# A change to a kernel

A Trainium2 kernel in raw Bass. Each change is traced through the code before it is run; then its result is given, and at the end why.

## The inputs

From the reference program:

~~~python
D_MODEL = 1024
BATCH = 1
SEQ = 1024
DEPTH = 1
D_MIX = D_MODEL
D_SGU = D_MIX // 2
SGU_GROUPS = 4
SGU_GROUP_DIM = D_SGU // SGU_GROUPS
CHUNK = 128
N_HEADS = 8
HEAD_DIM = (D_MIX - D_SGU) // N_HEADS
N_KV_HEADS = 2
GQA_GROUP = N_HEADS // N_KV_HEADS
ROT_DIM = HEAD_DIM // 4
ROPE_THETA = 500000.0
IDX_HEADS = 8
IDX_DIM = 64
TOPK_MAX = 256
Q_BLOCK = 128
D_FF = 4 * D_MODEL
EPS = 1e-6
COL_SIZES = (D_SGU, D_SGU,
             N_HEADS * HEAD_DIM,
             N_KV_HEADS * HEAD_DIM,
             N_KV_HEADS * HEAD_DIM,
             IDX_HEADS * IDX_DIM,
             IDX_DIM,
             IDX_HEADS)
D_IN = sum(COL_SIZES)
_first_inputs = first_inputs
_narrow_inputs = first_inputs
RWKV_WIDTH = D_MODEL // 2
RWKV_HEAD = 64
RWKV_HEADS = RWKV_WIDTH // RWKV_HEAD
DECAY_LORA = 64
AAA_LORA = 64
GATE_LORA = 128
LNX_EPS = 64e-5
DECAY_SCALE = math.exp(-0.5)
SSM_WIDTH = D_MODEL // 2
SSM_GROUP = 16
SSM_GROUPS = SSM_WIDTH // SSM_GROUP
SSM_STATE = 64
def setup_inputs(seed=0):
    out = dict(first_inputs(seed))
    for name, value in second_inputs(seed + 1).items():
        if name != "x":
            out[name + "_2"] = value
    return out
def setup_inputs(seed=0):
    import zlib
    import numpy as np
    out = dict(_drawn_inputs(seed))
    spreads = {}
    factors = {}
    for name, (base, spread) in spreads.items():
        noise = np.random.default_rng([zlib.crc32(name.encode()), seed]).standard_normal(out[name].shape)
        drawn = base * np.exp(spread * noise) if base else spread * noise
        out[name] = __import__('jax').numpy.asarray(drawn.astype(out[name].dtype))
    for name, factor in factors.items():
        out[name] = (out[name] * factor).astype(out[name].dtype)
    return out
~~~

## The kernel

This version passes the check below. Parts that the changes do not touch are left out, as marked.

~~~python
from contextlib import ExitStack, nullcontext
import numpy as np
import concourse.bass as bass
from concourse import mybir
P = 128
S = 1024
D = 1024
HALF = 512
KT = D // P
NT = S // P
D_SGU = 512
HEADS = 8
HD = 64
TOPK = 256
# ... lines 15 to 61 left out
        self.sem = nc.alloc_semaphore(name) if ctx is None else ctx.enter_context(nc.semaphore(name))
# ... lines 63 to 66 left out
    def __init__(self, of, base, every=1):
        self.sem, self.of, self.base, self.every = of.sem, of, base, every
    def at(self, count):
        return self.of.n + self.base + self.every * count
class Core:
    def __init__(self, nc, ctx, dram):
        self.nc, self.ctx, self.dram = nc, ctx, dram
        self.names, self.shared, self.passing = {}, {}, None
        self.ring_order, self.ring_turn = [], 0
        self.psum = ctx.enter_context(nc.psum_tensor("psum", [P, 8, HALF], F32))
# ... lines 77 to 99 left out
        self.dve_done = self.flag("dve_done")
        self.pool_done = self.flag("pool_done")
# ... lines 102 to 104 left out
    def sbuf(self, ctx, name, shape, dt=F32):
        n = self.names[name] = self.names.get(name, 0) + 1
        return ctx.enter_context(self.nc.sbuf_tensor(name if n == 1 else f"{name}_{n}", shape, dt))
# ... lines 108 to 116 left out
    def shared_flag(self, name):
        if name not in self.shared:
            self.shared[name] = Signal(self.nc, self.ctx, name)
        return self.shared[name]
# ... lines 121 to 125 left out
    def stay_busy(self, pe, bank, times):
        for _ in range(times):
            pe.matmul(self.psum[:, bank, 0:P], self.const("ident"), self.const("ident"), start=True, stop=True)
# ... lines 129 to 135 left out
    def const(self, name):
        at, n = CONST_AT[name]
        return self.consts[:, at:at + n]
class Chain:
    def __init__(self, eng, of):
        self.eng, self.of, self.n = eng, of, of.n
    def step(self, ins):
        ins.then_inc(self.of.sem, 1)
        self.n += 1
        return self.n
    def wait(self, n=None):
# ... lines 147 to 151 left out
    sem, value = chain
# ... lines 153 to 169 left out
def rms_norm(nc, K, ctx, src, tiles, out, gain, bias=None, add=None, size=None, eps="eps",
             side=None, store=None):
# ... lines 172 to 277 left out
def opening(nc, K, x, of, cos, sin, room, w_val):
    LATER = 2 * KT
    FIRST_BY_PE, ALTERNATE = KT + 1, 3
    psum = K.psum
    with ExitStack() as ctx:
# ... lines 283 to 297 left out
        _, after = K.turn_of_ring()
# ... lines 299 to 308 left out
        with nc.Block(no_gpsimd_drain=True) as block:
# ... lines 310 to 368 left out
            def _(dve):
                c = Chain(dve, K.dve_done)
                def add_slab(i):
# ... lines 372 to 377 left out
                    else:
                        dve.wait_ge(slab_added.sem, i)
                        ins = dve.scalar_tensor_tensor(out=to, in0=w, scalar=silu_c[:, k:k + 1], in1=to,
# ... lines 381 to 387 left out
                c(dve.tensor_scalar(turns[:, P:2 * P], K.const("rope_swap"), 1.0, None, op0=ALU.mult, op1=ALU.add,
                                    accum_out=other_sign[:]))
# ... lines 390 to 419 left out
            def _(act):
# ... lines 421 to 438 left out
                act.wait_ge(K.dve_done.sem, at["angle"])
                act.activation(cos[:], sin[:], ACT.Abs).then_inc(K.act_done.sem, 1)
                act.wait_ge(K.act_done.sem, act0 + 2)
                act.activation(cos[:], cos[:], ACT.Sin, scale=-1.0, bias=quarter[:]).then_inc(K.act_done.sem, 1)
                act.activation(sin[:], sin[:], ACT.Sin).then_inc(K.act_done.sem, 1)
# ... lines 444 to 455 left out
SCORED = [7, 6, 5, 4, 3, 2]
SIGNED = 2
HALF_ULP = 2.0 ** -24 * (1 + 2.0 ** -20)
def score_at(b):
    return P * (b * (b + 1) // 2)
# ... lines 461 to 473 left out
def rotate_and_score(nc, K, x, parts, rot, cos, sin, packed, partner, score, val, w_idx, w_val, bits):
# ... lines 475 to 477 left out
    psum = K.psum
    used0, loaded0 = K.slab_used.n + RING, [f.n for f in K.slab_loaded]
    ahead, after = K.turn_of_ring()
# ... lines 481 to 485 left out
    with ExitStack() as ctx:
# ... lines 487 to 514 left out
        with nc.Block(no_gpsimd_drain=True) as block:
# ... lines 516 to 547 left out
            def _(pe):
# ... lines 549 to 562 left out
                pe.wait_ge(K.shared_flag("w_val_landed").sem, K.shared_flag("w_val_landed").n)
# ... lines 564 to 591 left out
            def _(act):
# ... lines 593 to 609 left out
                for t in range(N):
# ... lines 611 to 616 left out
                    act.activation(rot[:, t, :], two(2 * (t % 2)), ACT.Copy).then_inc(K.acc_free.sem, 1)
# ... lines 618 to 620 left out
            def _(pool):
# ... lines 622 to 629 left out
                def unpack(g):
                    pool.wait_ge(rotated, g + 1)
                    for n, t in enumerate(GROUPS[g]):
                        for h in range(2):
                            at = 2 * TURN * n + h * TURN
                            pool.dma_start(rot[h * HD:h * HD + TURN, t, :], packed[at:at + TURN, :]).then_inc(unpacked.sem, 16)
# ... lines 636 to 648 left out
                pool.memset(score[:, 0:score_at(2)], 0.0).then_inc(causal_done, 1)
# ... lines 650 to 654 left out
                pool.wait_ge(causal_done, 3 + len(SCORED))
            @block.vector
            def _(dve):
# ... lines 658 to 661 left out
                def rotate(g):
# ... lines 663 to 665 left out
                    dve.stream_shuffle(other[rows], packed[rows, :], PARTNER).then_inc(swapped, 1)
                    dve.wait_ge(swapped, g + 1)
                    dve.tensor_tensor(out=packed[rows, :], in0=packed[rows, :], in1=cos[rows, :], op=ALU.mult).then_inc(times_cos, 1)
                    dve.tensor_tensor(out=other[rows], in0=other[rows], in1=sin[rows, :], op=ALU.mult).then_inc(times_sin, 1)
                    dve.wait_ge(times_cos, g + 1)
                    dve.wait_ge(times_sin, g + 1)
                    dve.tensor_tensor(out=packed[rows, :], in0=packed[rows, :], in1=other[rows], op=ALU.subtract).then_inc(rotated, 1)
# ... lines 673 to 677 left out
                def add_mod(q):
# ... lines 679 to 689 left out
                    else:
                        dve.wait_ge(mod_added.sem, mod_added.n + q)
                        ins = dve.scalar_tensor_tensor(out=to, in0=slab, scalar=weight, in1=to, op0=ALU.mult,
                                                       op1=ALU.add)
                    ins.then_inc(mod_added.sem, 1)
                def add_head(i):
# ... lines 696 to 703 left out
                    else:
                        dve.wait_ge(score_added, i)
                        ins = dve.scalar_tensor_tensor(out=to, in0=relu(i), scalar=w, in1=to, op0=ALU.mult, op1=ALU.add)
# ... lines 707 to 736 left out
    K.tile_split.n += KT
    for t in range(N):
# ... lines 739 to 746 stand in the diff
    NARROW, FOLDS = TILES - 1, 3
    UNFOLDED = (0, 10, 11, 12, 13, 14, 15, 20, 21, 22, 26, 29)
    folded = [i for i in range(31) if i not in UNFOLDED]
    LEFT = (SCORED[NARROW] + 1) * P >> (FOLDS - 1)
    ours, theirs = slice(SIGNED, TILES), slice(0, SIGNED)
    slabs = 2 * RING
    ahead, after = K.turn_of_ring()
    assert ahead
    with ExitStack() as ctx:
# ... lines 756 to 762 left out
        power = K.sbuf(ctx, "minus_half", [P, 1])
        above = K.sbuf(ctx, "above", [P, 2, S], mybir.dt.uint8)
# ... lines 765 to 771 stand in the diff
        bias = K.sbuf(ctx, "b_spatial", [P, 4, P])
        ms = K.sbuf(ctx, "mean_squares", [P, NT, 4])
        marks = K.sbuf(ctx, "marks", [P, (SCORED[NARROW] + 1) * P])[:]
        partner = K.sbuf(ctx, "rot_partners", [P, S])
        mixed = [rot[:, 2 + m // 2, m % 2 * HALF:(m % 2 + 1) * HALF] for m in range(4)] * 2
        mixed[6:8] = [merged[:, 4, m * HALF:(m + 1) * HALF] for m in range(2)]
        gated_squares = [rot[:, o, :] for o in GATED_SQUARES]
        gated_squared = K.sq_ready
        scrap = mixed[0]
        used0, loaded0, load0 = K.slab_used.n, [f.n for f in K.slab_loaded], K.load_done.n
        pool0, pe0 = K.pool_done.n, K.pe_done.n
        mod_made = K.shared_flag("mod_added")
        (slab_rounded, slab_split, token_ready, token_gelued, gate_gelued, squared, mean_made, power_set, inverted, normed, mask_made,
         mix_ready, mix_biased, test_made, signs_counted, narrow_folded, rows_packed, rotated) = (K.flag(n).sem for n in (
# ... lines 786 to 791 left out
        with nc.Block(no_gpsimd_drain=True) as block:
            @block.sync
            def _(sp):
                sp.dma_start(w[:], K.dram["w_spatial"]).then_inc(K.load_done.sem, 16)
                sp.dma_start(bias[:], K.dram["b_spatial"].broadcast_to([P, 4, P])).then_inc(K.load_done.sem, 16)
                sp.wait_ge(K.shared_flag("rot_unpacked").sem, K.shared_flag("rot_unpacked").n)
                for n, t in enumerate(LAST_ROTATED):
                    for h in range(2):
                        at, of = (2 * n + h) * TURN, h * HD
                        sp.dma_start(packed[at:at + TURN, :], rot[of:of + TURN, t, :]).then_inc(rows_packed, 16)
# ... lines 802 to 810 left out
                for n, t in enumerate(LAST_ROTATED):
                    for h in range(2):
                        at = (2 * n + h) * TURN
                        sp.dma_start(rot[h * HD:h * HD + TURN, t, :], packed[at:at + TURN, :]).then_inc(unpacked.sem, 16)
            @block.tensor
            def _(pe):
# ... lines 817 to 855 left out
                def mix(g):
# ... lines 857 to 860 left out
                    for h in range(2):
                        for q in range(4):
# ... lines 863 to 868 stand in the diff
                for n in range(4):
                    for k in range(4):
# ... lines 871 to 882 left out
                mix(0)
                gate(2)
# ... lines 885 to 899 stand in the diff
                    act.wait_ge(K.slab_used.sem, used0 + RING + RING + t + 1)
                    act.wait_ge(K.pe_done.sem, pe0 + 1)
                    act.activation(zu[:, t, :], K.psum[:, 2 * t:2 * t + 2, :].rearrange("p b f -> p (b f)"),
                                   ACT.Gelu_apprx_tanh).then_inc(gate_gelued, 1)
                def square(n):
# ... lines 905 to 907 left out
                    for g in range(4):
                        ins = act.activation(scrap[:, g * P:(g + 1) * P], zv[:, n, g * P:(g + 1) * P], ACT.Square,
                                             accum_out=ms[:, n, g:g + 1])
# ... lines 911 to 924 left out
                def count_signs(i):
                    act.wait_ge(test_made, i + 1)
                    for j in range(SIGNED):
                        b = SCORED[j]
                        if i:
                            act.wait_ge(signs_counted, SIGNED * (i - 1) + j + 1)
# ... lines 931 to 942 stand in the diff
                        gelu(n)
                    if i in SQUARES:
                        square(SQUARES[i])
                    if i in ROUNDED:
# ... lines 947 to 955 stand in the diff
                    b, before = SCORED[NARROW], FOLDS * folded.index(i)
                    pool.wait_ge(test_made, i + 1)
                    pool.tensor_scalar(marks, score[:, score_at(b):score_at(b + 1)], test[:, NARROW:NARROW + 1].bitcast(F32),
                                       None, op0=ALU.is_ge).then_inc(narrow_folded, 1)
# ... lines 960 to 988 left out
                def rotate_last(part):
                    rows, other = packed[turned_rows, :], partner[turned_rows, :]
                    if part == 0:
                        pool.wait_ge(rows_packed, 6 * 16 * len(LAST_ROTATED))
                        ins = pool.tensor_tensor(out=rows, in0=rows, in1=cos[turned_rows, :], op=ALU.mult)
                    elif part == 1:
                        ins = pool.tensor_tensor(out=other, in0=other, in1=sin[turned_rows, :], op=ALU.mult)
                    else:
                        pool.wait_ge(rotated, 2)
                        ins = pool.tensor_tensor(out=rows, in0=rows, in1=other, op=ALU.subtract)
                    ins.then_inc(rotated, 1)
                def gated(m):
                    g, h = m // 2, m % 2
                    pool.wait_ge(mix_biased, m + 1)
                    pool.tensor_tensor(out=zu[:, g, h * HALF:(h + 1) * HALF], in0=mixed[m],
                                       in1=zu[:, g, h * HALF:(h + 1) * HALF], op=ALU.mult).then_inc(K.pool_done.sem, 1)
# ... lines 1005 to 1009 left out
                for i in range(31):
                    if i in folded:
                        fold_narrow(i)
                    else:
                        pool.wait_ge(test_made, i + 1)
# ... lines 1015 to 1022 left out
                    for n in SCALED.get(i, ()):
                        scale(n)
                    for t in REST.get(i, ()):
# ... lines 1026 to 1032 stand in the diff
            def _(dve):
                c = Chain(dve, K.dve_done)
                def add_bias(m):
                    g = m // 2
                    dve.wait_ge(mix_ready, m + 1)
                    if m in (4, 5):
                        dve.wait_ge(K.pool_done.sem, pool0 + m - 3)
                    dve.scalar_tensor_tensor(
# ... lines 1041 to 1043 left out
                        .then_inc(mix_biased, 1)
# ... lines 1045 to 1048 left out
                def count_above(j, limit, op=ALU.is_ge):
                    if counted[j % 2]:
                        c.wait(counted[j % 2])
                    counted[j % 2] = c.step(dve.tensor_scalar(
                        above[:, j % 2, 0:(SCORED[j] + 1) * P], keys(j), limit, None, op0=op, op1=ALU.add,
                        accum_out=count[:, j:j + 1]))
                    return counted[j % 2]
# ... lines 1056 to 1059 left out
                def count_folded(i):
                    dve.wait_ge(narrow_folded, FOLDS * (folded.index(i) + 1))
                    c.wait(counted[NARROW % 2])
                    counted[NARROW % 2] = c.step(dve.tensor_scalar(
                        above[:, NARROW % 2, 0:LEFT], marks[:, 0:LEFT], 1.0, None, op0=ALU.mult, op1=ALU.add,
                        accum_out=count[:, NARROW:NARROW + 1]))
# ... lines 1066 to 1075 left out
                def add_mod_bias():
# ... lines 1077 to 1081 left out
                    for first, gain in ((16, "g_post_mix"), (40, "g_post_ffn")):
                        ins = dve.tensor_tensor(out=K.mod[:, first:first + 8], in0=K.mod[:, first:first + 8],
# ... lines 1084 to 1106 left out
                c.wait(next_test(theirs, 30, tested))
                dve.sem_inc(test_made, 1)
                for i in range(31):
# ... lines 1110 to 1116 left out
                    taken = c.step(dve.scalar_tensor_tensor(out=take[:, ours], in0=count[:, ours], scalar=TOPK - 0.5,
                                                            in1=below[:, ours], op0=ALU.is_ge, op1=ALU.not_equal))
                    dve.wait_ge(signs_counted, SIGNED * (i + 1))
                    theirs_taken = c.step(dve.tensor_tensor(out=take[:, theirs], in0=count[:, theirs], in1=most[:],
                                                            op=ALU.is_le))
                    added = add_bit(ours, bit, taken)
                    theirs_added = add_bit(theirs, bit, theirs_taken)
                    if bit:
                        tested = next_test(ours, bit - 1, added)
                        next_test(theirs, bit - 1, theirs_added)
# ... lines 1127 to 1142 stand in the diff
    K.load_done.n += 32
    unpacked.n += 32 * len(LAST_ROTATED)
    K.pool_done.n += 6
    K.pe_done.n += 1
    K.sq_ready.n += len(GATED_SQUARES)
    mod_made.n += 1
# ... lines 1149 to 1155 stand in the diff
    steps = [(b, u) for b in order for u in range(HEADS)]
    pairs = len(steps) // 2
    EVICT, DIVIDE, SQUARE, MEAN, SCALE, STORE = 18, 19, 19, 20, 21, 23
    BY_TOKEN, TURN_Y, VALUES_FROM = 9, 11, 5
    banks = [(i, half) for i, (b, _) in enumerate(steps) for half in range(1 if b < 4 else 2)]
    bank_of = {step: n for n, step in enumerate(banks)}
    last_bank = [max(n for n, (of, _) in enumerate(banks) if of == i) for i in range(len(steps))]
# ... lines 1163 to 1170 left out
    with ExitStack() as ctx:
        logit = rot[:, 0:COPIES, :]
        above = K.sbuf(ctx, "above", [P, S], mybir.dt.uint8)
        equal, rank = K.sbuf(ctx, "equal", [P, S]), K.sbuf(ctx, "rank", [P, S])
        count, need = K.sbuf(ctx, "count", [P, 1]), K.sbuf(ctx, "ties_needed", [P, 1])
# ... lines 1176 to 1179 left out
        y = K.sbuf(ctx, "y_by_token", [P, 2, HEADS, HD])
        scrap = K.sbuf(ctx, "square_out", [P, HEADS * HD])
# ... lines 1182 to 1188 left out
             "y_turned", "y_stored", "power_set", "gated_gain_taken"))
        psum = K.psum
# ... lines 1191 to 1196 stand in the diff
                return psum[:, bank, 0:n]
            return psum[:, bank:bank + 2, :].rearrange("p b f -> p (b f)")[:, 0:n]
        def wait_copied(eng, n):
            eng.wait_ge(p_copied[copier(n)], copied_by[n])
        def turned_bank(n):
# ... lines 1202 to 1204 left out
            return (turned[:, (i // HEADS) % 2, k:k + width, u % 2, u // 2, :],
                    psum[:, TURNED + n % 2, 0:width * P].rearrange("p (k t) -> p k t", t=P))
        def copies_of(i, who):
# ... lines 1208 to 1216 stand in the diff
            if steps[i][0] < 4:
                return [LOGITS + i % 4]
# ... lines 1219 to 1223 left out
        def wait_turned(eng, n):
            i = banks[n][0]
            eng.wait_ge(p_turned, n + 1)
            if i >= 2 * HEADS:
                eng.wait_ge(pv_ready, i // HEADS - 1)
        with nc.Block(no_gpsimd_drain=True) as block:
            @block.gpsimd
            def _(pool):
                for h in range(2):
                    half = gated[:, 3, h * HALF:(h + 1) * HALF]
                    pool.tensor_tensor(out=half, in0=out[:, 0, h * HALF:(h + 1) * HALF], in1=half, op=ALU.mult) \
                        .then_inc(K.pool_done.sem, 1)
# ... lines 1236 to 1243 stand in the diff
                wait_ties(pool, 1)
                for t in range(4):
                    pool.wait_ge(gain_taken, t + 1)
                    pool.tensor_tensor(out=gated[:, t, :], in0=gated[:, t, :], in1=gated_root, op=ALU.mult) \
                        .then_inc(gated_normed.sem, 1)
# ... lines 1249 to 1254 left out
            def _(pe):
# ... lines 1256 to 1297 left out
                def by_token(a):
                    pe.wait_ge(y_evicted, a + 1)
                    for j in range(4):
                        mm = pe.transpose(psum[:, VALUES + a % 2, j * P:(j + 1) * P], y_t[:, a % 2, j * P:(j + 1) * P],
                                          K.const("ident"))
                    mm.then_inc(y_by_token, 1)
                def turn_y(a):
                    pe.wait_ge(y_scaled, a + 1)
                    flat = y[:, a % 2].rearrange("p h d -> p (h d)")
                    for j in range(4):
# ... lines 1308 to 1319 stand in the diff
                    if p < pairs:
                        logits(p)
                    if p < 4:
                        K.stay_busy(pe, LOGITS + 1, 3)
                    if 1 <= p <= pairs:
                        turn(2 * p - 2)
                    if p == VALUES_FROM:
                        pe.wait_ge(gated_rooted.sem, gated_rooted.n + 1)
                    if VALUES_FROM <= p <= pairs:
                        values((p - VALUES_FROM) // 4, (p - VALUES_FROM) % 4)
                    if p == pairs + 1:
                        for part in range(4):
# ... lines 1332 to 1339 stand in the diff
                        turn_y(a)
            @block.scalar
            def _(act):
                def exponentials(i):
                    b, u = steps[i]
                    a, n = i // HEADS, (b + 1) * P
# ... lines 1346 to 1348 left out
                    act.activation(logit[:, i % COPIES, 0:n], logit[:, i % COPIES, 0:n], ACT.Exp, scale=-1.0,
                                   bias=low[:, a % 2, u:u + 1], accum_out=total[:, a % SUMS, u:u + 1]) \
# ... lines 1351 to 1354 left out
                def mean_square(a):
# ... lines 1356 to 1358 left out
                    act.activation(scrap[:], y[:, a % 2].rearrange("p h d -> p (h d)"), ACT.Square,
                                   accum_out=ms[:, a % 2:a % 2 + 1]).then_inc(y_squared, 1)
                def log_gated():
                    act.wait_ge(gated_summed.sem, gated_summed.n + 1)
                    act.activation(gated_root, psum[:, GATED_SUM:GATED_SUM + 2, :].rearrange("p b f -> p (b f)"), ACT.Ln,
                                   scale=1.0 / D_SGU, bias=K.col("eps")).then_inc(gated_rooted.sem, 1)
                def root_gated():
                    act.wait_ge(gated_rooted.sem, gated_rooted.n + 1)
                    act.activation(gated_root, gated_root, ACT.Exp, scale=-0.5).then_inc(gated_rooted.sem, 1)
# ... lines 1368 to 1376 stand in the diff
                        root_gated()
                    for n in copies_of(i - 1, 0):
# ... lines 1379 to 1381 left out
                    for a in due(i, EVICT, HEADS):
                        evict(a)
                    for a in due(i, SQUARE, HEADS):
                        mean_square(a)
            @block.vector
            def _(dve):
# ... lines 1388 to 1393 stand in the diff
                    if part == 0:
                        c(dve.tensor_scalar(above[:, 0:n], s, found_j, None, op0=ALU.is_gt, op1=ALU.add,
                                            accum_out=count[:]))
                    if part == 1:
                        c(dve.tensor_scalar(same, s, found_j, AWAY, op0=ALU.not_equal, op1=ALU.mult))
                    if part == 2:
                        c(dve.tensor_scalar(need[:], count[:], -AWAY, AWAY * TOPK, op0=ALU.mult, op1=ALU.add))
                        c(dve.tensor_tensor_scan(at, away[:].broadcast_to([P, n]), same, 0.0, ALU.add, ALU.subtract))
                    if part == 3:
                        c(dve.scalar_tensor_tensor(out=same, in0=at, scalar=need[:], in1=same, op0=ALU.subtract,
                                                   op1=ALU.min))
# ... lines 1405 to 1411 stand in the diff
                    if u == 0 and b in SCORED:
                        c.wait(selected[a - 1])
                    dve.wait_ge(logits_ready, i + 1)
                    if i >= COPIES:
                        dve.wait_ge(p_turned, last_bank[i - COPIES] + 1)
                    dve.tensor_tensor_reduce(out=logit[:, i % COPIES, 0:n], in0=keys(logit_banks(i)[0], n),
                                             in1=never[:, score_at(b):score_at(b + 1)], scale=-HD ** -0.5,
                                             scalar=3.0e38, op0=ALU.add, op1=ALU.min,
                                             accum_out=low[:, a % 2, u:u + 1]).then_inc(logits_masked, 1)
                def divide(a):
                    dve.wait_ge(exp_done, HEADS * (a + 1))
# ... lines 1423 to 1430 left out
                def mean(a):
                    m = ms[:, a % 2:a % 2 + 1]
                    dve.wait_ge(y_squared, a + 1)
                    dve.tensor_scalar(m, m, 1.0 / (HEADS * HD), EPS, op0=ALU.mult, op1=ALU.add).then_inc(mean_made, 1)
# ... lines 1435 to 1439 left out
                def store(a):
                    b = order[a]
                    dve.wait_ge(y_turned, a + 1)
                    dve.tensor_tensor(out=out[:, :, b * P:(b + 1) * P],
# ... lines 1444 to 1450 stand in the diff
                    if i % 2:
                        for n in copies_of(i - 2, 1):
                            to, of = turned_bank(n)
                            wait_turned(dve, n)
                            dve.tensor_copy(to, of).then_inc(copied_by_dve, 1)
                    if i // HEADS < len(SCORED):
                        select(i // HEADS, i % HEADS)
                    for a in due(i, DIVIDE, HEADS):
                        divide(a)
                    for a in due(i, MEAN, HEADS):
                        mean(a)
                    for a in due(i, SCALE, HEADS):
                        scale(a)
# ... lines 1464 to 1470 stand in the diff
    SLOTS, REC = 6, 7 * HALF
    x_kept, p1_kept_dram, hid_dram, s2_dram = kept
    ahead, after = K.turn_of_ring()
    assert ahead
    halves = (slice(0, HALF), slice(HALF, S))
    (x, x_operand), (room, room_operand), (hid_b, hid_operand) = x_twin, room_twin, hid_twin
    psum = K.psum
    ones = K.const("ones")
# ... lines 1479 to 1518 left out
    with ExitStack() as ctx:
        pairs, pairs_operand = K.twin(ctx, "h_half", [P, 2 * KT * HALF])
        parts, parts_operand = K.twin(ctx, "weight_parts", [P, 4 * KT * P])
# ... lines 1522 to 1647 left out
        with nc.Block(no_gpsimd_drain=True) if shared_block is None else nullcontext(shared_block) as block:
# ... lines 1649 to 1810 left out
            def _(pe):
# ... lines 1812 to 1869 left out
                def sum_squares(bank, group, begins=True, idle=0):
                    many = SQUARES[group][1]
                    for i in range(many):
                        j = begin[group] + i
                        K.stay_busy(pe, 4, idle)
                        wait(pe, sq_made, j + 1)
                        sum_of(bank, sq_at(j), begins=begins and i == 0, ends=i == many - 1).then_inc(sq_summed.sem, 1)
# ... lines 1877 to 1893 left out
                def up(what, i):
                    side, slot, of, bank = {
# ... lines 1896 to 2334 left out
            def _(dve):
# ... lines 2336 to 2352 left out
                def step(ins):
                    made[0] += 1
                    ins.then_inc(tmp_made.sem, 1)
# ... lines 2356 to 2405 left out
                def rest_of_first_h(k):
# ... lines 2407 to 2409 left out
                    if bias is None:
                        ins = dve.tensor_tensor(out=low, in0=of, in1=high, op=ALU.subtract)
                    else:
                        ins = dve.scalar_tensor_tensor(out=low, in0=of, scalar=bias(k), in1=high, op0=ALU.add, op1=ALU.subtract)
# ... lines 2414 to 2418 left out
                def make_term(of, a, b, sign=None):
                    if sign is None:
                        ins = dve.tensor_tensor(out=wide(of[2]), in0=a, in1=b, op=ALU.subtract)
                    else:
                        ins = dve.scalar_tensor_tensor(out=wide(of[2]), in0=a, scalar=-1.0, in1=b, op0=ALU.mult, op1=ALU.subtract)
# ... lines 2424 to 2749 left out
ALPHA, RHO, BETA, KAPPA, BETA_END, KAPPA_END, V_PART, N_PARTS = 0, 1, 2, 3, 4, 5, 6, 7
SHIFT_ORDER = (13, 12) + tuple(first + j for j in range(WT) for first in (0, 4, 8))
def shift_and_features(nc, K, h, parts, parts_dram, decay_dram, gate_dram, mag, s5_dram, w_ahead, block):
# ... lines 2753 to 2756 left out
    psum = K.psum
# ... lines 2758 to 2762 left out
    ahead, after = K.turn_of_ring()
# ... lines 2764 to 2783 left out
    with ExitStack() as ctx:
# ... lines 2785 to 2796 left out
        dt, are, small, em, theta, turns, cos, sin, half, t0, t1, nr, ar, ai, rden, cr, ci = (
# ... lines 2798 to 2886 left out
                    done(("before", j, g), dve.tensor_tensor(out=tmp[:, g, :], in0=run[:, g, :], in1=rate[:, g, :],
                                                             op=ALU.subtract))
# ... lines 2889 to 3347 left out
                    act.wait_ge(dve_sem, dve_at["before", j, g])
# ... lines 3349 to 3426 left out
def rwkv_chunks(nc, K, parts_dram, con, decay, y, bonus, gate, room, more_room, u_tokens, u_dram, block, w_parts):
    H, LEVELS = HEADS, 4
    TURNS = 4
    with ExitStack() as ctx:
# ... lines 3431 to 3450 left out
        parts = room.rearrange("p a s -> p (a s)")[:, 0:2 * N_PARTS * W2] \
# ... lines 3452 to 3474 left out
        psum = K.psum
# ... lines 3476 to 3500 left out
        with nullcontext():
# ... lines 3502 to 3518 left out
            def _(pe):
# ... lines 3520 to 3616 left out
                def grow(n, lv):
# ... lines 3618 to 3875 left out
            def _(dve):
# ... lines 3877 to 3940 left out
                def make_rho(n):
                    dve.wait_ge(maps_ready, n + 1)
                    for c in range(2):
                        ins = dve.tensor_tensor(out=rho[:, c], in0=bank_heads(4 + c, P)[:, :, 0:CH],
                                                in1=parts[:, n % 2, RHO, :, chunk(c)], op=ALU.add)
                    ins.then_inc(rho_made, 1)
                def make_y(n):
                    dve.wait_ge(inside_copied, 2 * n + 2)
                    dve.wait_ge(y_ready, n + 1)
                    for c in range(2):
                        at = y[:, :, n * P + c * CH:n * P + (c + 1) * CH]
                        ins = dve.tensor_tensor(out=at, in0=bank_heads(5)[:, c * WT:(c + 1) * WT, :], in1=at, op=ALU.add)
                    ins.then_inc(y_made, 1)
                def scale_y(n):
                    dve.wait_ge(rooted, n + 1)
                    dve.wait_ge(squared, n + 1)
                    for j in range(WT):
                        at = y[:, j, tokens(n)]
                        ins = dve.scalar_tensor_tensor(out=at, in0=at, scalar=K.col("lnx_w", j),
# ... lines 3960 to 4024 left out
            def _(pool):
# ... lines 4026 to 4041 left out
                def decays(n):
                    if n:
                        pool.wait_ge(m_made, n)
                    for c in range(2):
                        ins = pool.tensor_tensor(
# ... lines 4047 to 4075 left out
    ahead, after = K.turn_of_ring()
# ... lines 4077 to 4153 left out
def rwkv_output(nc, K, out, y, parts, w_parts, g_a, gate_dram, s5, s5_dram, u_dram, last_tile, block):
# ... lines 4155 to 4158 left out
    psum = K.psum
    used0, loaded0 = K.slab_used.n + RING, [f.n for f in K.slab_loaded]
    high0, split0, tile0, xhigh0 = K.slab_high.n, K.slab_split.n, K.tile_split.n, K.tile_high.n
    free0, gated0, load0, pool0 = K.acc_free.n + 2, K.posted.n + 2, K.load_done.n, K.pool_done.n
    ahead, after = K.turn_of_ring()
# ... lines 4164 to 4299 left out
def ssm_blocks(nc, K, s5, u, y, block):
    mag, table, q, win_t, toeplitz = s5
    N, B, QUADS = SSM_TILES, BLOCK, SSM_TILES // 4
    psum = K.psum
    with ExitStack() as ctx:
# ... lines 4305 to 4317 left out
        with nullcontext():
# ... lines 4319 to 4359 left out
            def _(pe):
# ... lines 4361 to 4369 left out
                def state_inputs(four):
                    pe.wait_ge(u_copied, 2 * four + 2)
                    if four >= 2:
                        pe.wait_ge(K.dve_done.sem, at["turned", four - 2])
# ... lines 4374 to 4391 left out
                def add_states(four):
                    if four == 0:
                        pe.wait_ge(q_landed.sem, q_landed.n + 16)
                    for o in range(2):
                        pe.wait_ge(K.dve_done.sem, at["states", four, o])
# ... lines 4397 to 4462 left out
def combine(nc, K, ya, yb, ys, gate, gate_dram, last_four, block):
# ... lines 4464 to 4470 left out
    psum = K.psum
    weights = [K.dram["w_glu"][n // 2 + KT * (n % 2)] for n in range(N)]
    ahead, after = K.turn_of_ring()
# ... lines 4474 to 4478 left out
    with ExitStack() as ctx:
# ... lines 4480 to 4483 left out
        gated, mixed, half_ready, half_passed = (K.flag(n).sem for n in (
# ... lines 4485 to 4488 left out
        with nullcontext():
# ... lines 4490 to 4569 left out
            def _(dve):
# ... lines 4571 to 4576 left out
                def gate_value(t):
                    dve.wait_ge(landed[t // 2].sem, landed0[t // 2] + 16)
                    dve.wait_ge(K.acc_free.sem, accfree0 + 2 * t + 1)
                    dve.tensor_tensor(out=yb[:, t, :], in0=yb[:, t, :], in1=gate[:, t, :], op=ALU.mult).then_inc(gated, 1)
                def mix(t, cols, count):
                    dve.wait_ge(gated, t + 1)
# ... lines 4583 to 4609 left out
def build(nc, dram):
    with ExitStack() as ctx:
        K = Core(nc, ctx, dram)
        full, narrow = KT * P, WT * P
        K.ring_order = [
            (dram["w_ada"], full), ([dram["w_rot"][t] for t in ROT_ORDER], full), (dram["w_v"], full),
            (dram["w_out"], full), ([dram["w_shift"][t] for t in SHIFT_ORDER], full), (dram["w_u2"], full),
            (dram["w_rwkv_proj"], narrow), ([dram["w_glu"][n // 2 + KT * (n % 2)] for n in range(2 * KT)], narrow),
            (dram["w_out2"], full),
        ]
        K.passing = []
        x_t = dram["x"].rearrange("(t p) s -> p t s", p=P)
        merged, merged_operand = K.twin(ctx, "merged", [P, KT, S])
        with ExitStack() as proj:
            rot = K.sbuf(proj, "q_k_qi_ki", [P, 10, S])
            val = K.sbuf(proj, "values", [P, NT, P])
            w_idx = K.sbuf(proj, "w_idx", [P, NT, HEADS])
# ... lines 4627 to 4632 stand in the diff
                    parts = K.pair(inner, "h", [P, KT, S])
# ... lines 4634 to 4641 stand in the diff
            ("x_kept", (P, KT, S)), ("first_products", (FT // 2, P, HALF)), ("hidden_terms", (FT // 2, P, 7 * HALF)),
            ("weight_sums", (FT // 2, P, HALF)))] for n in range(2)]
        mag = K.sbuf(ctx, "magnitude", [P, SSM_TILES])
        shared = ExitStack()
        block = shared.enter_context(nc.Block(no_gpsimd_drain=True))
        with ExitStack() as mid:
            x2 = K.twin(mid, "x2", [P, KT, S])
            o, o_operand = K.twin(mid, "o", [P, FT // 2, HALF])
            w_ahead = mix_and_ffn(nc, K, x2, (merged, merged_operand), (o, o_operand), dram["w_out"], x_t, dram["w_ff1"], dram["w_ff2"], lambda t: K.mod[:, 32 + t:33 + t],
# ... lines 4651 to 4659 left out
            parts = x2[1][:], o_operand[:].rearrange("p (t a) f -> p t (a f)", a=2)
# ... lines 4661 to 4810 left out
~~~

## The check

Each version is built for the chip and then run in the instruction-level simulator with its race detector on. The run must end, and the outputs must be finite and agree with the reference within bounds. A version can fail by a data race, a semaphore race, a deadlock, NaN or inf, wrong values, a read of memory that it has not written, or a refusal by the build. The simulator fills memory that was never written with NaN and refuses most reads of bytes that still belong to an earlier tile.

## Change 1, to the kernel above

~~~diff
--- before.py
+++ after.py
@@ -739,8 +739,8 @@
         K.slab_loaded[t % RING].n += 16
     for q in range(FIRST_BY_RING, LATER):
         K.slab_loaded[2 + q % 2].n += 16
-GATED_SQUARES, GATED_SUM = (0, 1, 4), 0
-def select_and_gate(nc, K, parts, merged, score, bits, rot, found, cos, sin, packed):
+GATED_SQUARES, GATED_SUM = (0, 1), 0
+def select_and_gate(nc, K, parts, merged, score, bits, rot, found, side, cos, sin, packed):
     high, low = parts
     zu = merged[:, 0:4, :]
     TILES = len(SCORED)
@@ -765,7 +765,7 @@
         signs = K.sbuf(ctx, "signs", [P, SIGNED, S], mybir.dt.bfloat16)
         count = K.sbuf(ctx, "count", [P, TILES])
         below = K.sbuf(ctx, "below_zero", [P, TILES])
-        most, side, grow = (K.sbuf(ctx, n, [P, SIGNED]) for n in ("most_less", "side", "to_next"))
+        most = K.sbuf(ctx, "most_less", [P, SIGNED])
         take, sign, test, top = (ints(n, [P, TILES]) for n in ("bit_taken", "sign_bits", "test_bits", "top_bit"))
         step = ints("step_bits", [P, 31, TILES])
         w = K.sbuf(ctx, "w_spatial", [P, 4, P])
@@ -863,6 +863,13 @@
                             mm = pe.matmul(K.psum[:, 2 * g + h, q * P:(q + 1) * P], zv[:, h * 4 + q, g * P:(g + 1) * P],
                                            w[:, g, :], start=True, stop=True)
                         mm.then_inc(mix_ready, 1)
+                def sum_squares(t):
+                    if t == 0:
+                        pe.wait_ge(mix_biased, 2)
+                    pe.wait_ge(gated_squared.sem, gated_squared.n + t + 1)
+                    for h in range(2):
+                        pe.matmul(K.psum[:, GATED_SUM + h, :], K.const("ones"), gated_squares[t][:, h * HALF:(h + 1) * HALF],
+                                  start=(t == 0), stop=False)
                 for n in range(4):
                     for k in range(4, KT):
                         tokens(n, k, 4, 3)
@@ -885,15 +892,11 @@
                 mix(1)
                 gate(3)
                 mix(2)
-                pe.wait_ge(mix_biased, 1)
-                K.stay_busy(pe, 0, 20)
+                sum_squares(0)
+                pe.wait_ge(mix_biased, 3)
+                K.stay_busy(pe, 2, 6)
                 mix(3)
-                pe.wait_ge(mix_biased, 4)
-                for t, squares in enumerate(gated_squares):
-                    pe.wait_ge(gated_squared.sem, gated_squared.n + t + 1)
-                    for h in range(2):
-                        pe.matmul(K.psum[:, GATED_SUM + h, :], K.const("ones"), squares[:, h * HALF:(h + 1) * HALF],
-                                  start=(t == 0), stop=False)
+                sum_squares(1)
             @block.scalar
             def _(act):
                 def gelu_gate(t):
@@ -931,12 +934,16 @@
                         act.activation(signs[:, j, 0:(b + 1) * P], score[:, score_at(b):score_at(b + 1)], ACT.Sign,
                                        scale=side[:, j:j + 1], bias=test[:, j:j + 1].bitcast(F32),
                                        accum_out=count[:, j:j + 1]).then_inc(signs_counted, 1)
+                def square_gated(t):
+                    act.wait_ge(K.pool_done.sem, pool0 + 2 * t + 2)
+                    act.activation(gated_squares[t], zu[:, t, :], ACT.Square).then_inc(gated_squared.sem, 1)
                 round_slab(0)
                 round_slab(1)
                 act.activation(scrap[:, 0:1], K.col("eps"), ACT.Gelu_apprx_tanh)
                 GELUS = {2: (0,), 3: (1,), 5: (2, 3), 10: (4,), 11: (5,), 15: (6, 7)}
                 SQUARES = {4: 0, 6: 1, 7: 2, 8: 3, 12: 4, 16: 5, 17: 6, 18: 7}
                 ROUNDED, GATES = {13: 0, 14: 1, 20: 2, 21: 3}, {19: 0, 22: 1, 25: 2, 29: 3}
+                GATED_SQUARED = {28: 0, 30: 1}
                 for i in range(31):
                     count_signs(i)
                     for n in GELUS.get(i, ()):
@@ -947,9 +954,8 @@
                         round_half(ROUNDED[i])
                     if i in GATES:
                         gelu_gate(GATES[i])
-                for t, squares in enumerate(gated_squares):
-                    act.wait_ge(K.pool_done.sem, pool0 + 2 * t + 2)
-                    act.activation(squares, zu[:, t, :], ACT.Square).then_inc(gated_squared.sem, 1)
+                    if i in GATED_SQUARED:
+                        square_gated(GATED_SQUARED[i])
             @block.gpsimd
             def _(pool):
                 def fold_narrow(i):
@@ -1026,7 +1032,6 @@
                         rest_of_half(t)
                     for m in GATED.get(i, ()):
                         gated(m)
-                pool.wait_ge(test_made, 32)
                 gated(4)
                 gated(5)
             @block.vector
@@ -1127,16 +1132,7 @@
                         c.wait()
                         dve.sem_inc(test_made, 1)
                 c.wait()
-                c(dve.tensor_tensor(out=found[:, theirs], in0=found[:, theirs], in1=top[:, theirs], op=ALU.bitwise_or))
-                dve.sem_inc(test_made, 1)
-                for j in range(SIGNED):
-                    count_above(j, found[:, j:j + 1].bitcast(F32), ALU.is_gt)
-                c(dve.scalar_tensor_tensor(out=grow[:], in0=found[:, theirs].bitcast(F32), scalar=-HALF_ULP, in1=side[:],
-                                           op0=ALU.mult, op1=ALU.mult))
-                c(dve.scalar_tensor_tensor(out=grow[:], in0=count[:, theirs], scalar=TOPK - 0.5, in1=grow[:],
-                                           op0=ALU.is_ge, op1=ALU.mult))
-                c(dve.tensor_tensor(out=found[:, theirs].bitcast(F32), in0=found[:, theirs].bitcast(F32), in1=grow[:],
-                                    op=ALU.add))
+                c.step(dve.tensor_tensor(out=found[:, theirs], in0=found[:, theirs], in1=top[:, theirs], op=ALU.bitwise_or))
                 K.dve_done.n = c.n
                 add_bias(6)
                 add_bias(7)
@@ -1149,7 +1145,7 @@
     K.slab_used.n += slabs
     for f in K.slab_loaded:
         f.n += 32
-def attend(nc, K, rot, val, never, found, out, gated):
+def attend(nc, K, rot, val, never, found, side, out, gated):
     LOGITS, TURNED, VALUES = 4, 2, 0
     COPIES, SUMS = 4, 4
     order = [1] + SCORED + [0]
@@ -1191,6 +1187,7 @@
         p_copied = (copied_by_act, copied_by_dve)
         gated_squares = turned[:, 1].rearrange("p k g j t -> p (k g j t)")[:, 0:S]
         gated_root = rot[:, COPIES, :]
+        squares_of = {2: gated_root, 3: gated_squares}
         gated_squared, gated_summed, gated_rooted, gated_normed = K.sq_ready, K.sq_used, K.root_ready, K.scaled
         def keys(bank, n):
             if n <= HALF:
@@ -1208,9 +1205,11 @@
             if not 0 <= i < len(steps):
                 return []
             return [n for n in range(bank_of[(i, 0)], last_bank[i] + 1) if copier(n) == who]
-        tie_steps, before_ties = 6, K.dve_done.n + 1
-        def wait_ties(eng, a):
-            eng.wait_ge(K.dve_done.sem, before_ties + tie_steps * (a + 1))
+        tie_steps, settle_steps, before_ties = 6, 4, K.dve_done.n + 1
+        def ties_of(j):
+            return before_ties + tie_steps * (j + 1) + settle_steps * min(j + 1, SIGNED)
+        def wait_ties(eng, j):
+            eng.wait_ge(K.dve_done.sem, ties_of(j))
         def logit_banks(i):
             if i < HEADS:
                 return [LOGITS + 2 * (i % 2)]
@@ -1236,8 +1235,8 @@
                 pool.memset(power[:], -0.5).then_inc(power_set, 1)
                 wait_ties(pool, 0)
                 for t in range(4):
-                    if t == 3:
-                        pool.wait_ge(gated_squared.sem, gated_squared.n + 1)
+                    if t in squares_of:
+                        pool.wait_ge(gated_squared.sem, gated_squared.n + t - 1)
                     pool.tensor_scalar(gated[:, t, :], gated[:, t, :], K.col("g_out_sgu", t), None, op0=ALU.mult) \
                         .then_inc(gain_taken, 1)
                 pool.wait_ge(gated_rooted.sem, gated_rooted.n + 2)
@@ -1308,12 +1307,13 @@
                         mm = pe.transpose(psum[:, VALUES + a % 2, j * P:(j + 1) * P], flat[:, j * P:(j + 1) * P],
                                           K.const("ident"))
                     mm.then_inc(y_turned, 1)
-                def sum_gated():
-                    pe.wait_ge(gated_squared.sem, gated_squared.n + 1)
+                def sum_gated(t):
+                    pe.wait_ge(gated_squared.sem, gated_squared.n + t - 1)
                     for h in range(2):
-                        mm = pe.matmul(psum[:, GATED_SUM + h, :], K.const("ones"), gated_squares[:, h * HALF:(h + 1) * HALF],
-                                       start=False, stop=True)
-                    mm.then_inc(gated_summed.sem, 1)
+                        mm = pe.matmul(psum[:, GATED_SUM + h, :], K.const("ones"),
+                                       squares_of[t][:, h * HALF:(h + 1) * HALF], start=False, stop=(t == 3))
+                    if t == 3:
+                        mm.then_inc(gated_summed.sem, 1)
                 for name in ("rot_unpacked", "rot_last_unpacked"):
                     pe.wait_ge(K.shared_flag(name).sem, K.shared_flag(name).n)
                 for p in range(pairs + 5):
@@ -1332,8 +1332,8 @@
                             values(NT - 1, part)
                     if 1 <= p <= pairs:
                         turn(2 * p - 1)
-                    if p == 2:
-                        sum_gated()
+                    if p in (1, 2):
+                        sum_gated(p + 1)
                     for a in due(p, BY_TOKEN, 4):
                         by_token(a)
                     for a in due(p, TURN_Y, 4):
@@ -1368,9 +1368,10 @@
                 for i in range(len(steps) + 8):
                     if i < len(steps):
                         exponentials(i)
-                    if i == 3:
-                        act.wait_ge(K.pool_done.sem, K.pool_done.n + 2)
-                        act.activation(gated_squares, gated[:, 3, :], ACT.Square).then_inc(gated_squared.sem, 1)
+                    if i in (1, 3):
+                        act.wait_ge(K.pool_done.sem, K.pool_done.n + i - 1)
+                        act.activation(squares_of[2 + i // 2], gated[:, 2 + i // 2, :], ACT.Square) \
+                            .then_inc(gated_squared.sem, 1)
                     if i == 5:
                         log_gated()
                     if i == 9:
@@ -1388,6 +1389,15 @@
                 c = Chain(dve, K.dve_done)
                 selected = []
                 c(dve.memset(away[:], AWAY))
+                def settle(j):
+                    n, found_j = (SCORED[j] + 1) * P, found[:, j:j + 1].bitcast(F32)
+                    c(dve.tensor_scalar(above[:, 0:n], never[:, score_at(SCORED[j]):score_at(SCORED[j] + 1)], found_j, None,
+                                        op0=ALU.is_gt, op1=ALU.add, accum_out=count[:]))
+                    c(dve.scalar_tensor_tensor(out=need[:], in0=found_j, scalar=-HALF_ULP, in1=side[:, j:j + 1],
+                                               op0=ALU.mult, op1=ALU.mult))
+                    c(dve.scalar_tensor_tensor(out=need[:], in0=count[:], scalar=TOPK - 0.5, in1=need[:],
+                                               op0=ALU.is_ge, op1=ALU.mult))
+                    c(dve.tensor_tensor(out=found_j, in0=found_j, in1=need[:], op=ALU.add))
                 def select(j, part):
                     s, n = never[:, score_at(SCORED[j]):score_at(SCORED[j] + 1)], (SCORED[j] + 1) * P
                     found_j, same, at = found[:, j:j + 1].bitcast(F32), equal[:, 0:n], rank[:, 0:n]
@@ -1405,7 +1415,7 @@
                     if part == 4:
                         c(dve.scalar_tensor_tensor(out=s, in0=s, scalar=found_j, in1=same, op0=ALU.is_le, op1=ALU.mult))
                         selected.append(c.n)
-                        assert c.n == before_ties + tie_steps * (j + 1)
+                        assert c.n == ties_of(j)
                 def mask(i):
                     b, u = steps[i]
                     a, n = i // HEADS, (b + 1) * P
@@ -1444,7 +1454,10 @@
                                       in0=psum[:, VALUES + a % 2, :].rearrange("p (j t) -> p j t", t=P),
                                       in1=K.col("g_out_attn", 0, 4).unsqueeze(2).broadcast_to([P, 4, P]),
                                       op=ALU.mult).then_inc(y_stored, 1)
+                settle(0)
                 for i in range(len(steps) + 10):
+                    if i == HEADS - 3:
+                        settle(1)
                     if i < len(steps) and i % 2 == 0:
                         mask(i)
                         mask(i + 1)
@@ -1464,7 +1477,7 @@
                     for a in due(i, STORE, HEADS):
                         store(a)
                 K.dve_done.n = c.n
-        for f, n in ((gated_squared, 1), (gated_summed, 1), (gated_rooted, 2), (gated_normed, 4), (K.pool_done, 2)):
+        for f, n in ((gated_squared, 2), (gated_summed, 1), (gated_rooted, 2), (gated_normed, 4), (K.pool_done, 2)):
             f.n += n
 def mix_and_ffn(nc, K, x_twin, room_twin, hid_twin, weights, x_from, w_up, w_down, gain, bias, first, x_dram, kept, out=None, shared_block=None):
     OUTS, MIX, PAIRS, STEPS = 4, 2 * KT, FT // 2, 56
@@ -4627,6 +4640,7 @@
             score = K.sbuf(proj, "score", [P, score_at(NT)])
             bits = K.sbuf(proj, "bit_table", [P, 2, 31], I32)
             found = K.sbuf(proj, "found_bits", [P, len(SCORED)], I32)
+            side = K.sbuf(proj, "side", [P, SIGNED])
             with ExitStack() as angles:
                 cos, sin, packed = (K.sbuf(angles, name, [P, S]) for name in ("cos", "sin", "rot_rows"))
                 with ExitStack() as inner:
@@ -4634,8 +4648,8 @@
                     w_val = score[:, 0:KT * 136].rearrange("p (k f) -> p k f", k=KT)
                     opening(nc, K, merged, x_t, cos, sin, rot, w_val)
                     rotate_and_score(nc, K, merged, parts, rot, cos, sin, packed, score[:, 0:S], score, val, w_idx, w_val, bits)
-                select_and_gate(nc, K, parts, merged, score, bits, rot, found, cos, sin, packed)
-            attend(nc, K, rot, val, score, found, merged[:, 4:8, :], merged[:, 0:4, :])
+                select_and_gate(nc, K, parts, merged, score, bits, rot, found, side, cos, sin, packed)
+            attend(nc, K, rot, val, score, found, side, merged[:, 4:8, :], merged[:, 0:4, :])
         K.clear_passing()
         x3 = nc.dram_tensor("x3", (P, KT, S), F32).ap()
         kept = [[nc.dram_tensor(f"{name}_{n}", shape, F32).ap() for name, shape in (
~~~

### Trace

1. Inventory.
- `GATED_SQUARES` becomes (0, 1). `select_and_gate` takes `side`; its own `side` and `grow` go.
- PE: `sum_squares(t)` uses banks 0 and 1; `stay_busy` moves from bank 0 to bank 2.
- ACT: `square_gated` runs at i=28 and i=30 inside the loop.
- Pool: the `test_made` 32 wait before `gated(4)` goes.
- DVE: the tail count and nudge of `found` go, and so does a `test_made` increment.
- `attend`: squares for t=2 (`rot[:, 4, :]`) and t=3; new `ties_of` and `settle(0)`/`settle(1)`; `sum_gated` at p=1 and p=2; `gated_squared` advances by 2.
- `build`: `side` is allocated in `proj`.

2. PSUM banks on PE. `mix(g)` writes bank `2 * g + h`, which is m. `sum_squares(0)` waits `mix_biased` 2, so m=0 and m=1 are consumed and banks 0 and 1 are free. Then `pe.wait_ge(mix_biased, 3)` covers m=2, the reader of bank 2, before `K.stay_busy(pe, 2, 6)`. DVE may still read bank 3, a different bank. `mix(3)` writes banks 6 and 7. The printed PE order puts nothing in banks 0 and 1 between the two sums.

3. Accumulation. t=0 has start=True in each bank. t=1 has start=False, and `attend` adds t=2 and t=3 with start=False. By the Trainium skill's PSUM page, a `first_mm` clears only its own 2 KiB bank in the quadrants written, so bank 2, 6 or 7 starts do not disturb these sums. In `attend`, TURNED is banks 2 and 3 and logits are banks 4 and up. `values`, on banks 0 and 1, starts at p=5 after `gated_rooted.n + 1`, which follows `gated_summed`. The four squares are each added once.

4. Could ACT at i=28 deadlock? `square_gated(0)` needs `pool0 + 2`, from `gated(0)` and `gated(1)`. It stands after `count_signs(28)`, so `signs_counted` has reached 58. DVE can finish i=28 and make `test_made` 30, so Pool can enter i=29. A `gated(1)` placed at Pool i=30 would need `count_signs(29)` and close a cycle. The table `GATED` is left out. PE has `mix(0)` before `gate(2)`, whose gelu is at ACT i=25, so the values exist in time. Nothing printed forms the cycle. `square_gated(1)` at i=30 follows `count_signs(30)`, so even `gated(3)` at Pool i=30 is reachable.

5. PE blocked in `sum_squares(0)`: does ACT or Pool need later PE work to reach i=28? `gate(3)`, used by ACT at i=29, is already issued, and so is `mix(2)`. Of the PE work that another engine waits for in this block, only `mix(3)` follows, wanted by `add_bias(6)` and `add_bias(7)` after the DVE loop. No cycle there.

6. The removed Pool wait. `gated(4)` reads `zu[:, 2, :]`, written by `gelu_gate(2)` on ACT at i=25. Pool's last loop wait on `test_made` is for 31. That increment follows DVE's wait on `signs_counted` 60, i.e. after `count_signs(29)`, which ACT executes after i=25; the skill states ACT as strict FIFO. The operand `mixed[4]` is `rot[:, 2, 0:512]`, ordered by `mix_biased` 5. `gated(4)` never used `found`. `test_made` now peaks at 31: one initial plus 30 while `bit` is nonzero. ACT's and Pool's largest wait is i+1 = 31, so no waiter is starved.

7. The earlier write into `rot[:, 0]` at i=28. `mixed` occupies rows 2, 3 and `merged[:, 4]`. The old squares for row 0 waited only for `pool0 + 2` too and were not ordered after `mix(3)`, but they followed ACT's i=29 and i=30 work, whose only printed operands are score, signs, `side`, `test`, `count`, `zu` and PSUM. No printed line reads rows 0 or 1 there; the members of `LAST_ROTATED` are left out.

8. `side`. The same name is passed through as `[P, SIGNED]` and its writers are in the left-out lines under that name; ACT reads it as scale. It now lives in `proj`, still open during `attend`. Eight bytes per partition of content; growth is tiny. No printed line still uses `grow`.

9. `settle`. The old sequence counts keys above `found`, forms -HALF_ULP * found * side, masks it by count >= 255.5, and adds. The new one does the same per column. Scores for j=0 are read before `select(0, 4)` rewrites them; j=1 is settled at i=5, before `select(1, 0)` at i=8. `above`, `count` and `need` are DVE scratch; at i=5 select(0) has finished with them (part 4 ran at i=4). Each call uses `c(...)`, the same form by which `select` chains its dependent operations.

10. Does `found` cross the block safely with `c.step` lacking a wait? `K.dve_done.n = c.n` includes it, and `attend` starts with `c(dve.memset(away[:], AWAY))` on the same counter, whose awaited value implies the earlier increment. The OR is complete before `settle(0)` reads.

11. Counts, with B = `before_ties`. `settle(0)` gives B+4, select(0) gives B+10; `ties_of(0)` = B+6+4. `settle(1)` gives B+14, select(1) gives B+20; `ties_of(1)` = B+12+8. j=2: B+26 against B+18+8. j=5: B+44 against B+36+8. The asserts hold, and Pool's two waits match.

12. `attend` squares. ACT at i=1 waits `pool_done.n + 0`; the previous block added 6, so `gated(4)` and `gated(5)` are included and `gated[:, 2]` is complete. At i=3 it waits +2, from Pool's first two multiplies, which have no wait printed ahead of them. Pool's gain on t=2 waits +1 and on t=3 waits +2, so it does not overwrite unsquared data.

13. `gated_root`: the square at i=1 is read by `sum_gated(2)` at p=1 after +1. `log_gated` overwrites it at i=5 only after `gated_summed`, incremented by the t=3 matmul; matmuls complete in program order by the TensorE page. `turned[:, 1]` serves attention from step 8 on and holds the t=3 square as before.

14. Progress at p=1: the PE wait needs ACT's i=1 square, after `exponentials(1)`, which `turn(1)` ahead of it needs anyway. At p=2 the need is ACT i=3, fed by `logits(1)` from p=1; ACT i=1 copies step 0, turned at p=1, and the i=3 square precedes that trip's copies. Progress holds.

15. Bookkeeping: `sq_ready` advances 2 in `select_and_gate` and 2 in `attend`, matching 2+2 increments. `pool_done` stays 6 and 2.

16. Weighing. The riskiest new access is ACT's square of `zu[:, 0, :]` into `rot[:, 0]` inside the loop, closed for data by `act.wait_ge(K.pool_done.sem, pool0 + 2 * t + 2)`; its residue is the unprinted `GATED` placement. No printed line yields a fault, so the forecast is a pass.

Verdict before the run: it passes the check (chance of passing: 80 in 100).

### Result

The version failed with a data race.

~~~text
RaceCondition: Single-core race (core 0)
WRITE(count_2) without proper synchronization with prior op READ(rot_rows) that updates rot_last_unpacked to 16, but this WRITE only waited on rot_last_unpacked >= 0. The prior op is SDMA packets on HWDGE queue of SP (qSPDynamicHW) engines 0,1,2,3,4,5,6,7,8,9,10,11,12,13,14,15 (#90 on engine 0).
Prior Instruction I-1814 :  SP DMACopy wait:S[last_rows_rotated]>=3 out=[dt.float32@q_k_qi_ki_set+8192:[[10240, 16], [1, 1024]]] in=[dt.float32@rot_rows_set:[[1024, 16], [1, 1024]]] queue=qSPDynamicHW mode=Copy oob_is_err=True cce_op=AluOpType.bypass single_packet=False ant_dge_precooked=False  update:S[rot_last_unpacked]+=16
Current Instruction I-4619 : DVE TensorScalarPtr wait:S[dve_done]>=367 out=[dt.uint8@above_2_set:[[1024, 128], [1, 1024]], dt.float32@count_2_set:[[1, 128], [1, 1]]] in=[dt.float32@score_set+3584:[[4608, 128], [1, 1024]], dt.float32@found_bits_set:[[6, 128], [1, 1]]] op0=AluOpType.is_gt reverse0=False op1=AluOpType.add reverse1=False apply_transpose=False is_tensor_scalar_addr=False is_scalar_tensor_tensor=False is_tensor_tensor_scan=False negate_second_output=False  update:S[dve_done]++1
~~~

## Trying a fix

The message's prior line is the first SP copy of `packed` (`rot_rows`) into `rot`, which raises `rot_last_unpacked` to 16. Its current line is the DVE `is_gt` count writing `count_2`, so `settle(0)`; `count_2` evidently reuses bytes of `rot_rows`, which closes with `angles`. The 367 belongs to `dve_done`; on `rot_last_unpacked` DVE has waited for 0. Before the change, the first write of `count` came from `select(0, 0)`, behind `mask(0)` and its wait on `logits_ready`; PE waits for both unpack flags before its first logits. The change put `settle(0)` ahead of the loop, hence ahead of that inherited order, so step 9's DVE scratch is not free. DVE must wait for the flag's full count, `32 * len(LAST_ROTATED)`. A direct wait before `settle(0)` keeps its place and covers `above` and `need`; `settle(1)` at i=5 is already behind logits.

~~~diff
--- before.py
+++ after.py
@@ -1455,4 +1455,5 @@
                                       in1=K.col("g_out_attn", 0, 4).unsqueeze(2).broadcast_to([P, 4, P]),
                                       op=ALU.mult).then_inc(y_stored, 1)
+                dve.wait_ge(K.shared_flag("rot_last_unpacked").sem, K.shared_flag("rot_last_unpacked").n)
                 settle(0)
                 for i in range(len(steps) + 10):
~~~

The flag's full count stands for every last unpack copy, so all reads of `rot_rows` precede DVE's writes of `count`, `above` and `need`. The copies were issued in the previous block and need nothing from `attend`, and PE already waits for the same value, so no deadlock arises. The wait adds no `dve_done` increment, leaving `ties_of` intact. The remaining risk is another early access or rounding difference that this race hid. Chance of passing: 84 in 100.

The patched version failed with a data race.

~~~text
RaceCondition: Single-core race (core 0)
WRITE(q_k_qi_ki) without proper synchronization with prior op READ(q_k_qi_ki) which is Pool instruction #209, but this WRITE is only synchronized with Pool instructions through #208.
Prior Instruction I-2651 :  PL TensorTensor wait:S[mix_biased]>=5 out=[dt.float32@merged_set+2048:[[8192, 128], [1, 512]]] in=[dt.float32@q_k_qi_ki_set+2048:[[10240, 128], [1, 512]], dt.float32@merged_set+2048:[[8192, 128], [1, 512]]] op=AluOpType.mult  update:S[pool_done]++1
[cut]
~~~

### A second try, on top of the first

The first race is gone and another that it hid now shows; that cause was right. The prior line is Pool's `gated(4)` (`mix_biased` 5), reading `mixed[4]`, which is `rot[:, 2, 0:HALF]` at element 2048. The writer is cut; by the code it is `mask(2)`, writing `logit[:, 2, 0:256]`. Before the change, ACT squared t=2 after `pool0 + 6` and PE summed it before any logits, which carried that order to DVE. Now PE's last square, t=1, waits only for `pool0 + 4`. ACT's i=1 wait comes too late: `sum_gated(2)` follows `logits(1)` in PE's p=1. `mask(4)` and later are behind it, and `mask(3)` needs only `gated(2)`. DVE needs `K.pool_done.n` before `mask(2)`. Waiting before the loop covers `gated(5)` on the same row too.

~~~diff
--- before.py
+++ after.py
@@ -1456,4 +1456,5 @@
                                       op=ALU.mult).then_inc(y_stored, 1)
                 dve.wait_ge(K.shared_flag("rot_last_unpacked").sem, K.shared_flag("rot_last_unpacked").n)
+                dve.wait_ge(K.pool_done.sem, K.pool_done.n)
                 settle(0)
                 for i in range(len(steps) + 10):
~~~

`K.pool_done.n` already includes the six gated products, so `gated(4)` and `gated(5)` finish before DVE writes row 2. They depend only on the previous block, hence no deadlock. Pool's two further increments in `attend` come after the six counted ones in its own order, which keeps the wait sound. No DVE count moves. A further hidden race or a value difference from the moved settling remains possible. Chance of passing: 82 in 100.

The patched version passed the check.

The run confirms both waits together, in the simulator and not on a chip. The first wait was also run alone, and the first race did not return; the second wait was never run alone. That `mask(2)` is the second writer, fed by `logits(1)`, is read from the code: the second message is cut before its current line, and the body of `logits` is left out. The patch cures both races but adds more order than needed: `settle(0)`, `mask(0)` and `mask(1)` now also wait for Pool's products and could have overlapped them. "DVE needs `K.pool_done.n` before `mask(2)`" is too much: columns 0 to 255 need only `gated(4)`, `pool0 + 5`. That wait could stand in `mask` at i=2.

## Why change 1 failed

The deciding rule is that a semaphore wait orders only what its chain reaches, and bytes that an engine reuses need such an order, or a drain or barrier that covers them, against each earlier user on another engine or queue that may still be under way. For SP's copies it comes from the first message, and the Trainium skill's DMA page agrees: only the full completion increment shows that a DMA is done. The old tail count was protected in another way: it used the earlier block's own `count`, while `packed` was still allocated.

The second fault falls under the same rule for a Pool read. The end of a block with `no_gpsimd_drain=True` did not supply the order, as the second message shows: DVE is held to a Pool compute instruction only through a chain that includes that instruction's own increment, that of a later Pool compute instruction, or a later Pool drain.

On a chip nothing printed holds DVE back from `settle(0)` in the failing version, so a late copy would put overwritten words into `rot`; how likely that timing is was not run.

The trace in hindsight. Step 9 went wrong: "`above`, `count` and `need` are DVE scratch". It checked reuse inside `attend` only, never who last held those bytes. Printed were `packed` in `angles`, SP's final copies from it, the new allocations in `attend`, and PE's wait for `rot_last_unpacked`. Step 10 followed `found` alone across the boundary.

Step 6 justified the removed Pool wait by the operands that `gated(4)` reads, and missed what the shortened `GATED_SQUARES` took away for the next writer of `rot[:, 2, :]`. Step 12 checked the `pool_done` wait for ACT's square but not for DVE. Step 16's "No printed line yields a fault" is therefore false for both races.

To carry over. When work moves ahead of an engine's first cross-engine wait in a block, or a wait chain loses a member, check each buffer that the engine then writes, scratch included, against the earlier reads and writes of those bytes by others that may still be under way, those of earlier blocks and of DMAs among them.
